# A change to a kernel

A Trainium2 kernel in Tile. Each change is traced through the code before it is run; then its result is given, and at the end why.

## The inputs

From the reference program:

~~~python
D_MODEL = 1024
BATCH = 1
SEQ = 512
DEPTH = 1
D_MIX = D_MODEL
C_CONV = D_MIX // 2
C_POOL = D_MIX - C_CONV
CONV_HEADS = 8
CONV_WIDTH = 31
POOL_WINDOWS = (2, 4, 8, 16)
N_POOL_GROUPS = len(POOL_WINDOWS)
POOL_GROUP = C_POOL // N_POOL_GROUPS
D_IN = 2 * C_CONV + C_POOL
D_FF = ((8 * D_MODEL // 3 + 255) // 256) * 256
RMS_EPS = 1e-6
LN_EPS = 1e-5
DEPTH_2 = 2
CHUNK = 64
Q_BLOCK = 128
N_A_LAYERS = DEPTH_2 // 2
N_B_LAYERS = DEPTH_2 - N_A_LAYERS
HEAD_DIM = 64
FOX_HEADS = D_MODEL // HEAD_DIM
DIFF_HEADS = D_MODEL // (2 * HEAD_DIM)
DIFF_V_DIM = 2 * HEAD_DIM
D_FF_2 = 2816
CONV_WIDTH_2 = 3
ROPE_THETA = 10000.0
RMS_EPS_2 = 1e-5
DN_ALPHA = (2 * DEPTH_2) ** 0.25
DN_BETA = (8 * DEPTH_2) ** -0.25
_drawn_inputs = setup_inputs
def setup_inputs(seed=0):
    out = dict(first_inputs(seed))
    for name, value in second_inputs(seed + 1).items():
        if name != "x":
            out[name + "_2"] = value
    return out
def setup_inputs(seed=0):
    import zlib
    import numpy as np
    out = dict(_drawn_inputs(seed))
    spreads = {}
    factors = {'b_in': 5.846, 'ln_b': 5.491, 'b_subln_g_2': 8.0, 'ffn_conv_b_2': 6.331}
    for name, (base, spread) in spreads.items():
        noise = np.random.default_rng([zlib.crc32(name.encode()), seed]).standard_normal(out[name].shape)
        drawn = base * np.exp(spread * noise) if base else spread * noise
        out[name] = __import__('jax').numpy.asarray(drawn.astype(out[name].dtype))
    for name, factor in factors.items():
        out[name] = (out[name] * factor).astype(out[name].dtype)
    return out
~~~

## The kernel

This version passes the check below. Parts that the changes do not touch are left out, as marked.

~~~python
import math
from contextlib import ExitStack, contextmanager
from functools import partial
from itertools import chain, cycle
import numpy as np
import concourse.bass as bass
import concourse.tile as tile
from concourse import mybir
from concourse._compat import with_exitstack
F32 = mybir.dt.float32
F32R = mybir.dt.float32r
BF16 = mybir.dt.bfloat16
# ... lines 13 to 17 left out
P = 128
S = 512
D = 1024
NT = S // P
KD = D // P
D_FF = 2816
NF = D_FF // P
# ... lines 25 to 27 left out
DIFF_HEADS = 8
# ... lines 29 to 34 left out
LEAD = 4
# ... lines 36 to 51 left out
        self.tiles, self.n = tiles, tiles[0].shape[1]
# ... lines 53 to 57 left out
class Half:
# ... lines 59 to 70 left out
    def mms(self, j, *tiles):
        self.fetch(j)
        for i in tiles:
            if i not in self.ps:
                self.ps[i] = self.net.acc.tile([P, 512], F32, name="ta", tag="acc")
            c = slice(i * P, (i + 1) * P)
            lh, ll = self.ops[j]
            self.net.mm3(self.ps[i], (lh[:, c], ll[:, c]), self.pieces[j], j == 0, j == self.kt - 1)
class Net:
    def __init__(self, ctx, tc, a):
        self.ctx, self.tc, self.nc, self.a = ctx, tc, tc.nc, a
        nc = self.nc
        pool = lambda name, bufs=1, **kw: ctx.enter_context(tc.tile_pool(name=name, bufs=bufs, **kw))
        self.const = pool("const")
        self.big = pool("big")
        self.raw = pool("raw", 2)
        self.wp = pool("wp", 4)
        self.rows = pool("rows", 2)
        self.sm = pool("sm", 4)
        self.dram = pool("dram", 1, space=DRAM)
# ... lines 91 to 93 left out
        self.xt = pool("xt")
        self.new_xt()
        self.ident = self.const.tile([P, P], F32, name="ident")
        self.vec = self.const.tile([P, V_N], F32, name="vec")
        self.mhalf = self.const.tile([P, NT], F32, name="mhalf")
# ... lines 99 to 112 stand in the diff
        return (self.nc.scalar.activation(hi, src, AF.Copy),
                (engine or self.nc.vector).tensor_tensor(lo, src, hi.bitcast(F32), op=ALU.subtract))
    def _sources(self):
        a = self.a
        def packed(w, n):
            for c in range(n):
                yield w[c], 2048
        def ffn(w):
            yield from packed(a[w + "_lead"], LEAD)
            yield from blocks(w)
# ... lines 123 to 137 stand in the diff
                j = 0
                while j < kt:
                    k = order[j]
                    n = min(4, kt - j)
                    yield w[k * P:(k + n) * P, half * 512:half * 512 + 512].rearrange("(k p) c -> p k c", p=P), n * 512
                    j += n
        seq = range(KD)
# ... lines 145 to 208 stand in the diff
            self.loaded += [lambda o=o: ([flat[:, o:o + 1024]], None) for o in range(0, n, 1024)]
            return True
        self.nc.sync.dma_start(out=flat, in_=src[:, :2048])
        two = None
        def begin():
            nonlocal two
            two = self.more.tile([P, 3, 512], F32, name="raw", tag="raw")
            self.nc.sync.dma_start(out=two[:, 0, :], in_=src[:, 2048:])
            return [flat[:, 1024:]], None
        self.nc.gpsimd.dma_start(out=raw[:, 0:4:2, :], in_=raw[:, 1:4:2, :], accum_op=ALU.add)
        def more():
            gp(two[:, 1, :], raw[:, 2, :], raw[:, 1, :], op=ALU.add)
            gp(two[:, 2, :], two[:, 1, :], two[:, 0, :], op=ALU.add)
            return [two[:, 1:3, :].rearrange("p s c -> p (s c)")], None
        self.loaded += [begin, more, lambda: ([flat[:, :1024]], None), lambda: ([two[:, 0, :]], None)]
        return True
    def _convert(self):
        while len(self.loaded) < LOAD_AHEAD and self._load():
            pass
# ... lines 228 to 234 stand in the diff
            for src in parts:
                n = math.prod(src.shape[1:])
# ... lines 237 to 252 stand in the diff
            for i in self.converted[-n]:
                es.enter_context(self.tc.issue_after(i.ins))
            yield
    def piece(self):
        while len(self.ready) < 1 + AHEAD and self._convert():
            pass
        return self.ready.pop(0)
# ... lines 260 to 263 left out
    def rstd(self, var, n, eps, scale=1.0):
        nc = self.nc
        t = self.sm.tile([P, NT], F32, name="rs_t", tag="rs_t")
        nc.vector.tensor_scalar(t[:, :n], var, scale, eps, op0=ALU.mult, op1=ALU.add)
# ... lines 268 to 270 left out
    def to_xt(self, y, i, affine=None):
        nc = self.nc
        for b in range(2):
# ... lines 274 to 281 left out
            last = self.split(self.xh[:, c[0], c[1]], self.xl[:, c[0], c[1]], pt)
# ... lines 283 to 340 left out
        self.nc.scalar.activation(g, b, AF.Copy, scale=ALPHA)
# ... lines 342 to 345 left out
    def turn(self, last=False, n=NT):
# ... lines 347 to 357 left out
    def f_tile(self, ps, piece, t0=0, t1=S):
        wh, wl = piece
# ... lines 360 to 362 left out
    def f_phase(self, chunks, evac, lead=2):
        new = lambda: self.acc.tile([P, S], F32, name="fa", tag="acc")
# ... lines 365 to 372 left out
        for c, tiles in head:
# ... lines 374 to 379 left out
    def sums(self, g, new, tmp, zs):
        A, B = slice(0, 4), slice(4, 8)
        t, u = slice(0, 256), slice(256, 512)
        here = lambda k, q: (self.xh[:, k, q], self.xl[:, k, q])
        gp = self.nc.gpsimd.tensor_tensor
        for x, (k, q) in zip(tmp, ((A, t), (A, u), (B, t), (B, u))):
            h, l = here(k, q)
            gp(x, h.bitcast(F32), l.bitcast(F32), op=ALU.add)
        b11, b12, b21, b22 = tmp
        ops = ((b11, b22, ALU.add), (b11, b12, ALU.add), (b21, b22, ALU.add), (b21, b11, ALU.subtract), (b12, b22, ALU.subtract))
        n, z = len(zs), {}
        def add(m):
            if m < len(ops):
                z[m] = zs[m % n]()
                x, y, op = ops[m]
                gp(z[m], x, y, op=op)
        for m in range(n):
            add(m)
        g.update({2: here(A, t), 5: here(B, u), 1: new(1), 6: new(6), 7: new(7), 4: here(B, t), 3: here(A, u)})
        for m, i in enumerate((1, 6, 7, 4, 3)):
            yield
            self.split(*g[i], z[m])
            add(m + n)
    def fast_chunk(self, g, done, apart):
        nc = self.nc
        w0, w1, w2 = [self.piece() for _ in range(3)]
        part = lambda w, h: tuple(x[:, 512 * h:512 * h + 512] for x in w)
        r1, a22, r3, r4, r2, a11 = part(w0, 0), part(w0, 1), part(w1, 0), part(w1, 1), part(w2, 0), part(w2, 1)
        def product(ps, w, b, first=True, **kw):
# ... lines 409 to 419 left out
        on, kw = dict(first=False, skip_group_check=True), dict(skip_group_check=True)
# ... lines 421 to 425 left out
        with self.tc.high_priority(offset=250):
# ... lines 427 to 429 left out
        with self.tc.high_priority(offset=250):
# ... lines 431 to 447 left out
        for half, tail in enumerate((2, tail)):
# ... lines 449 to 477 left out
    def block1_mix(self, g):
        nc, tc, a = self.nc, self.tc, self.a
        with ExitStack() as es:
# ... lines 481 to 494 left out
            with tc.manual_schedule(engines={mybir.EngineType.PE, mybir.EngineType.Activation, mybir.EngineType.DVE}):
                junk = cva[:, 0:2, :].rearrange("p a b -> p (a b)")
                norm = lambda i: (self.yp.tile([P, D], F32, name="y", tag="y"), self.rms_stat(i, junk))
                scale = lambda i, yr: self.rms_scale(i, g, *yr)
                n0, n1 = norm(0), norm(1)
                scale(0, n0)
                scale(1, n1)
# ... lines 502 to 505 left out
                scale(2, n2)
                self._convert()
                n3 = norm(3)
                self.to_xt(n2[0], 2)
                scale(3, n3)
# ... lines 511 to 516 stand in the diff
            nc.gpsimd.dma_start(out=inv, in_=a["inv"].rearrange("p (g c) -> p g c", c=16))
            wpr = ta()
            nc.gpsimd.dma_start(out=wpr.rearrange("p (g c) -> p g c", c=P), in_=a["w_pool"].rearrange("g p c -> p g c"))
            wph = one.tile([P, 512], F32R, name="wph")
            wpl = one.tile([P, 512], F32R, name="wpl")
            with tc.issue_after(last[0].ins), tc.issue_after(last[1].ins):
                self.split(wph, wpl, wpr)
            w = lambda c, j: self.v(V_WDW + c * TAPS + j)
            tw = [one.tile([P, 4 * TAPS], F32R, name=f"tw{e}") for e in "hl"]
            with tc.issue_after(last[0].ins), tc.issue_after(last[1].ins):
                self.split(*tw, self.v(V_WDW, 4 * TAPS))
            diag = {}
            def diagonals(c):
                dh = tmp.tile([P, NPE[c], P], F32R, name="dh", tag="dh", bufs=1)
                dl = tmp.tile([P, NPE[c], P], F32R, name="dl", tag="dl", bufs=1)
                with tc.issue_after(last[0].ins), tc.issue_after(last[1].ins):
                  for j in range(NPE[c]):
                    q = c * TAPS + j
                    nc.scalar.activation(dh[:, j, :], self.ident, AF.Copy, scale=tw[0].bitcast(F32)[:, q:q + 1])
                    nc.scalar.activation(dl[:, j, :], self.ident, AF.Copy, scale=tw[1].bitcast(F32)[:, q:q + 1])
                diag[c] = dh, dl
            def glu(c, pa, pb):
# ... lines 539 to 541 left out
                nc.vector.scalar_tensor_tensor(u[:, PAD:], pa, self.v(V_BIN + c), sg, op0=ALU.add, op1=ALU.mult)
# ... lines 543 to 547 left out
            def conv(c, u):
                part = tmp.tile([P, S], F32, name="part", tag="part")
# ... lines 550 to 598 left out
            def evac(c, pa, pb):
                c = IN_ORDER[c]
                behind()
                if c < 4:
# ... lines 603 to 605 left out
                    waiting.append(partial(conv_pe, c, uh, ul, *conv(c, u)))
                else:
                    for q, ps in enumerate((pa, pb)):
                        i = 2 * (c - 4) + q
                        with tc.high_priority(offset=400):
                            p = next(ps_)
                            nc.scalar.activation(p[:, 16:], ps, AF.Identity, bias=self.v(V_BIN + 8 + i))
                            waiting.append(partial(pool_pe, *pool_group(i, p)))
            self.f_phase(6, evac, lead=1)
            behind()
            def conv_norm():
                norm = []
                for i in range(NT):
# ... lines 619 to 627 left out
                    nc.vector.tensor_scalar(n, pt, mv[:, 0:1], r, op0=ALU.subtract, op1=ALU.mult)
                    norm.append(n)
                for c in range(4):
# ... lines 631 to 634 left out
                    nc.scalar.activation(z, pt.rearrange("p a b -> p (a b)"), AF.Silu, bias=self.v(V_LNB + c), scale=self.v(V_LNG + c))
                    self.split(*ysel(c), z)
            conv_norm()
            g = self.row(R_FFN)
            def out(i, half, ps):
                x = self.X[:, i, half * 512:(half + 1) * 512]
                nc.vector.tensor_tensor(x, ps, x, op=ALU.add)
                if half:
# ... lines 643 to 648 stand in the diff
            pool, self.fz = (fs.enter_context(self.tc.tile_pool(name=n, bufs=1)) for n in ("sums", "fz"))
            self.f_phase(LEAD, evac)
            rows = lambda r: hT[:, r:r + 2, :].rearrange("p a (b c) -> p (a b) c", c=256)
            tmp = [rows(NF - KD + 2 * i) for i in range(4)]
            zs = [lambda i=i: rows(LEAD + 2 * i) for i in range(5)]
            new = lambda n: tuple(pool.tile([P, 4, 256], F32R, name=f"g{n}{e}") for e in "hl")
            b = {}
            with self.behind(3), self.tc.issue_after(self.powed.ins):
                for _ in self.sums(b, new, tmp, zs):
# ... lines 658 to 663 stand in the diff
                    ps = {}
# ... lines 665 to 685 stand in the diff
        self.hp.append(es.enter_context(self.tc.tile_pool(name="hp", bufs=6, reuse_waits="tile")))
# ... lines 687 to 693 stand in the diff
        def mms(ps, a, ca, b, cb, start, stop, tiles=(0, 1), **kw):
            for i in tiles:
                c, d = slice(256 * ca + i * P, 256 * ca + i * P + P), slice(512 * cb, 512 * cb + 512)
                self.mm3(ps[i], (a[0][:, c], a[1][:, c]), (b[0][:, d], b[1][:, d]), start, stop, **kw)
        def add(i, half, ps, op=ALU.add, begin=False):
            x = self.X[:, i, 512 * half:512 * half + 512]
            if begin:
                first(x, ps, op)
            else:
                TT(x, x, ps, op=op)
        def run(fetch, products, tail, wait=False):
            ops = []
            for g in range(G):
                while len(ops) < min(G, g + 1 + FETCH):
                    ops.append(fetch(len(ops)))
                if g < G - tail:
# ... lines 710 to 716 left out
            for f in products:
                for g in range(G - tail, G):
                    f(g, *ops[g])
                f(None)
        def product(ps, a, ca, b, cb, begin, then):
            kw = {} if begin else on
            def f(g, *ops):
                if g is None:
                    then()
                else:
                    mms(ps, ops[a], ca, ops[b], cb, begin and g == 0, g == G - 1, **kw)
            return f
        def fetch1(g):
            if g + 1 < G:
                self.ahead.append(self.pair(hT, g + 1))
            return *self.ahead.pop(0), self.piece(), self.piece()
        def end1():
            for i in (0, 1):
                add(i, 0, R[i], begin=True)
        def end2():
            for i in (0, 1):
                add(i, 0, W[i])
        def end3():
            for i in (0, 1):
# ... lines 741 to 759 stand in the diff
                done(i)
        self.pinned.enter_context(self.tc.manual_schedule(engines={mybir.EngineType.PE}))
        self.biases()
        run(fetch2, [product(R, 0, 1, 1, 0, False, end5), product(Q, 0, 0, 1, 1, False, end6)], 2)
# ... lines 764 to 774 stand in the diff
            mms(R, *third(g), False, False, **on)
        for g in range(G - tail, G):
            third(g)
        if not last:
            self.new_xt()
        for i in (0, 1):
            if self.turns:
                self.turn(n=1)
# ... lines 783 to 789 stand in the diff
        with ExitStack() as es:
            pool = lambda name, bufs=1: es.enter_context(tc.tile_pool(name=name, bufs=bufs))
            hT = pool("hT").tile([P, NF, S], F32, name="hT")
            tmp = pool("fft", 2)
            self.more = pool("more", 2)
            self.hp = [pool("early", 2)]
            def evac(c, pg, pu):
                s = tmp.tile([P, S], F32, name="sg", tag="sg")
# ... lines 798 to 803 stand in the diff
                self.turns.append(partial(self.to_xt, self.X[:, i, :], i))
            self.down(es, hT, lambda x, ps, op: nc.vector.tensor_tensor(x, x, ps, op=op), done)
    def residual(self, g, b, n):
        nc = self.nc
        def out(i, half, ps):
            x = self.X[:, i, half * 512:(half + 1) * 512]
            nc.vector.scalar_tensor_tensor(x, x, ALPHA, ps, op0=ALU.mult, op1=ALU.add)
            if half:
                self.ln_xt(i, g, b, n)
        return out
    def conv_ffn(self, layer, last):
        nc, tc, a = self.nc, self.tc, self.a
        with ExitStack() as es:
            pool = lambda name, bufs=1: es.enter_context(tc.tile_pool(name=name, bufs=bufs))
            hT = pool("hT").tile([P, NF, S], F32, name="hT")
# ... lines 819 to 821 left out
            def tapped(m, ps, t):
                w = lambda j: self.v(V_CW + (layer * 44 + m) * 3 + j)
                nc.scalar.activation(t, ps, AF.Identity, bias=self.v(V_CB + layer * 44 + m), scale=w(2))
                nc.vector.scalar_tensor_tensor(t[:, 1:], ps[:, :S - 1], w(1), t[:, 1:], op0=ALU.mult, op1=ALU.add)
                nc.vector.scalar_tensor_tensor(t[:, 2:], ps[:, :S - 2], w(0), t[:, 2:], op0=ALU.mult, op1=ALU.add)
                return t
            def evac(c, pg, pv):
                g = tapped(c, pg, hT[:, c, :])
                v = tapped(NF + c, pv, tmp.tile([P, S], F32, name="tv", tag="tv"))
# ... lines 831 to 836 stand in the diff
            if last:
                self.pinned.close()
    def scores_mask(self, pool, name):
        nc = self.nc
# ... lines 841 to 847 left out
    def projections(self, done):
        for m in range(len(done)):
            piece = self.piece()
            ps = self.acc.tile([P, S], F32, name="pj", tag="acc")
            for k in range(KD):
                c = slice(k * P, (k + 1) * P)
                self.mm3(ps, (piece[0][:, c], piece[1][:, c]), (self.xh[:, k, :], self.xl[:, k, :]), k == 0, k == KD - 1)
                if k == KD - 1:
                    done[m](m // 2, ps)
                yield
    def fast_projections(self, done, g):
        for m in range(8):
            yield from self.fast_chunk(g, lambda e, ps: done[e](m, ps), False)
# ... lines 861 to 868 left out
    def places(self, pool):
        t = {}
        def new(n):
            if n == 1:
                return tuple(pool.tile([P, 4, 256], F32R, name=f"g{n}{e}") for e in "hl")
            if not t:
                t[0] = self.big.tile([P, 4, 4, 256], F32R, name="g67", tag="X")
            return tuple(t[0][:, 2 * (n - 6) + e] for e in range(2))
        return new
    def paired(self, pool, src, scale=1.0, query=False, bufs=2):
# ... lines 879 to 897 left out
    def fox(self):
        nc, tc, a = self.nc, self.tc, self.a
        with ExitStack() as es:
            pool = lambda name, bufs=1: es.enter_context(tc.tile_pool(name=name, bufs=bufs))
            self.more = pool("more")
            one = pool("fox")
            two = pool("fox2", 2)
# ... lines 905 to 908 left out
            def v_out(i, half, ps):
                src = ps.rearrange("p (j e d) -> p j e d", e=2, d=64)
                dst = va[:, 4 * half:4 * half + 4, i]
                hi, lo = dst[:, :, 0:4:3, :], dst[:, :, 1:3, :]
                self.split(hi, lo, src)
            self.fz = two
            sums, g = None, {}
            def lhs_v(k, half):
                nonlocal sums
                if k == 4 and not half:
                    self.spill()
                    f32 = lambda tag, c: two.tile([P, c], F32, name="sum", tag=tag)[:, :1024].rearrange("p (a b) -> p a b", b=256)
                    sums = self.sums(g, self.places(one), [f32(tag, 1024) for tag in ("qh", "qh", "kh", "kh")], [partial(f32, "p", 1280)] * 2)
                    next(sums)
                elif half and k in (1, 3, 5):
                    with self.behind(1):
# ... lines 925 to 930 stand in the diff
            wfl = one.tile([P, P], F32R, name="wfl")
            self.split(wfh, wfl, wf)
            H = FOX_HEADS
            ps = self.wk.tile([P, S], F32, name="pf", tag="wk")
            for k in range(KD):
                c = slice(k * H, (k + 1) * H)
                self.mm3(ps[:H, :], (wfh[:, c], wfl[:, c]), (self.xh[:, k, :], self.xl[:, k, :]), k == 0, k == KD - 1)
            z = two.tile([H, S], F32, name="fz", tag="o")
            nc.scalar.activation(z, ps[:H, :], AF.Identity, bias=self.vec[:H, V_BF:V_BF + 1])
            e = two.tile([H, S], F32, name="fe", tag="o")
            nc.vector.scalar_tensor_tensor(e, z, -1.0, z, op0=ALU.mult, op1=ALU.max)
            nc.scalar.activation(e, e, AF.Exp, scale=-1.0)
            nc.scalar.activation(e, e, AF.Ln, bias=1.0)
            nc.vector.tensor_scalar(z, z, 0.0, None, op0=ALU.min)
            nc.vector.tensor_tensor_scan(z, z, e, 0.0, op0=ALU.add, op1=ALU.subtract)
            cd = self.dram.tile([H, S], F32, name="cd")
            nc.gpsimd.dma_start(out=cd, in_=z)
            for _ in sums:
                pass
            qs, ks, cbs = {}, {}, {}
            def q_done(j, ps):
                qs[j] = self.paired(two, ps, -0.125, True, bufs=2)
            def k_done(j, ps):
                ks[j] = self.paired(two, ps, bufs=2)
# ... lines 955 to 974 left out
            def turn(p):
                for blocks, off in groups:
# ... lines 977 to 980 left out
                    n = len(blocks) * P
                    self.split(pT[:, 0, off:off + n], pT[:, 1, off:off + n], t[:, :n])
            cols = ((0, 0, 512), (128, 512, 384), (256, 1152, 256), (256, 896, 256))
            def values(u):
# ... lines 985 to 990 left out
                if e == 0:
                    o_[j] = two.tile([P, S], F32, name="o", tag="o")
                o = o_[j]
                r, q = slice(64 * e, 64 * e + 64), slice(64 - 64 * e, 128 - 64 * e)
                nc.scalar.activation(o[r, :], po[q, :], AF.Copy)
                nc.vector.tensor_tensor(o[r, :], po[r, :], o[r, :], op=ALU.add)
                if e == 1:
                    vj = va[:, j].rearrange("p a b c -> p (a b c)")
                    self.split(vj[:, :S], vj[:, S:], o)
            steps = self.fast_projections([q_done, k_done], g)
            go = lambda n: [next(steps, None) for _ in range(n)]
            go(56)
            self.low = nc.gpsimd
# ... lines 1004 to 1009 stand in the diff
                    values(u - 1)
                go(3)
                turn(p)
                go(7)
# ... lines 1014 to 1017 left out
            def lhs(k, half):
# ... lines 1019 to 1021 left out
            self.t_phase(KD, lhs, self.residual(g, b, 0), pin=True)
    def diff(self):
        nc, tc, a = self.nc, self.tc, self.a
        with ExitStack() as es:
            pool = lambda name, bufs=1: es.enter_context(tc.tile_pool(name=name, bufs=bufs))
            one = pool("diff")
            two = pool("diff2", 2)
# ... lines 1029 to 1036 left out
            nc.vector.tensor_tensor(ld, lp[:, 0:4:2, :], lp[:, 1:4:2, :], op=ALU.mult)
            ls = one.tile([P, 2], F32, name="ls")
            nc.vector.tensor_reduce(ls, ld, axis=AX.X, op=ALU.add)
            nc.scalar.activation(ls, ls, AF.Exp)
            nlam = one.tile([P, 1], F32, name="lam")
            nc.vector.tensor_tensor(nlam, ls[:, 1:2], ls[:, 0:1], op=ALU.subtract)
            nc.vector.tensor_scalar(nlam, nlam, LAMBDA_INIT, None, op0=ALU.subtract)
            sub = one.tile([P, 1], F32, name="sub")
            nc.vector.tensor_scalar(sub, self.v(V_SUB), 1.0 - LAMBDA_INIT, None, op0=ALU.mult)
            def v_out(i, half, ps):
                nc.scalar.activation(vt[:, i, half * 512:(half + 1) * 512], ps, AF.Copy)
            def rope(ps):
                z = two.tile([P, S], F32, name="z", tag="z")
                nc.scalar.activation(z, ps, AF.Copy)
                zs = two.tile([P, S], F32, name="zs", tag="zs")
                for h in range(4):
                    o = (h ^ 1) * 32
                    nc.sync.dma_start(out=zs[h * 32:h * 32 + 32, :], in_=z[o:o + 32, :])
                nc.vector.tensor_tensor(zs, zs, cs[:, 1, :], op=ALU.mult)
                nc.vector.tensor_tensor(z, z, cs[:, 0, :], op=ALU.mult)
                nc.vector.tensor_tensor(z, z, zs, op=ALU.add)
# ... lines 1058 to 1063 stand in the diff
            def k_done(h, ps):
                ks[h] = self.paired(two, rope(ps), bufs=3)
            def scores(h, qb):
                n = (qb + 1) * P
                ex, su = [], []
                for e in range(2):
# ... lines 1070 to 1072 left out
                    p = two.tile([P, S], F32, name="p", tag=f"p{e}", bufs=2 if e else 3)
                    sm = self.sm.tile([P, 1], F32, name="se", tag="se")
                    nc.scalar.activation(p[:, :n], sc[:, :n], AF.Exp, bias=nm, accum_out=sm)
                    ex.append(p)
                    su.append(sm)
# ... lines 1078 to 1082 left out
                nc.vector.scalar_tensor_tensor(r, su[0], nlam, r, op0=ALU.mult, op1=ALU.mult)
                nc.vector.scalar_tensor_tensor(ex[0][:, :n], ex[1][:, :n], r, ex[0][:, :n], op0=ALU.mult, op1=ALU.add)
                return ex[0]
            def turn(qb, p):
# ... lines 1087 to 1090 left out
                at = two.tile([P, S], F32, name="at", tag="at", bufs=3)
# ... lines 1092 to 1103 left out
                on = two.tile([P, NT, P], F32, name="on", tag="on", bufs=1)
                nc.vector.tensor_tensor(on, po, rs.unsqueeze(2).to_broadcast([P, NT, P]), op=ALU.mult)
                return on
            def finish(h, on):
# ... lines 1108 to 1110 left out
                nc.scalar.activation(oT[:, h, :], t, AF.Copy, scale=sub)
            def lhs(k, half):
                self.split(self.xh[:, k, :], self.xl[:, k, :], oT[:, k, :])
                return self.xh[:, k, :], self.xl[:, k, :]
            out = Half(self, KD, partial(lhs, half=0))
            def begin():
                while out.done < EARLY:
                    if out.done < finished[0]:
                        for i in (0, 1):
                            out.mms(out.done, i)
                            yield
                        out.done += 1
                    else:
                        yield
            finished = [0]
            self.low = nc.gpsimd
            steps = chain(self.projections([q_done, k_done] * 8), begin())
            go = lambda n: [next(steps, None) for _ in range(n)]
            go(40)
            units = [(h, qb) for h in range(DIFF_HEADS) for qb in range(NT)]
            N = len(units)
            p, at, po, on = {}, {}, {}, {}
# ... lines 1133 to 1138 stand in the diff
                go(1)
                if n < N:
                    at[n] = turn(units[n][1], p.pop(n))
                go(1)
                m = n - 1
                if 0 <= m < N:
                    h, qb = units[m]
                    if qb == 0:
                        po[h] = self.acc.tile([P, NT, P], F32, name="po", tag="acc")
                    values(h, qb, at.pop(m), po[h])
                    if qb == NT - 1:
                        on[m] = h, normed(h, po.pop(h))
                go(1)
                if m - 2 in on:
                    finish(*on.pop(m - 2))
# ... lines 1154 to 1156 left out
            def lhs1(k, half):
                return self.xh[:, k, :], self.xl[:, k, :]
            g, b = self.row(R_AG + 1), self.row(R_AB + 1)
            self.t_phase(KD, lhs1, self.residual(g, b, 2), pin=True, begun=out)
# ... lines 1161 to 1174 left out
def tile_net(ctx: ExitStack, tc: tile.TileContext, a: dict):
# ... lines 1176 to 1181 left out
    n.conv_ffn(1, True)
def _pack(w, cols):
    c = w[:, np.asarray(cols)].reshape(KD, P, -1, 2, P)
    return np.ascontiguousarray(c.transpose(2, 1, 3, 0, 4)).reshape(-1, P, 2 * D)
# ... lines 1186 to 1191 stand in the diff
    v = v.reshape(v.shape[:-1] + (-1, P))
    return np.moveaxis(v, -1, 0)
def layout(i):
    f = np.float32
    z = {k: np.ascontiguousarray(v) for k, v in i.items()}
    a = {}
    a["x"] = z["x"].reshape(S, D)
    pairs = [(c * P, 512 + c * P) for c in range(4)] + [(1024 + c * P, 1024 + (c + 1) * P) for c in (0, 2)]
    a["w_in"] = _pack(z["w_in"][0], _tiles(*[o for c in IN_ORDER for o in pairs[c]]))
    a["w_pool"] = z["w_pool"][0]
    a["w_out"] = z["w_out"][0]
    gu = np.concatenate([z["w_gate"][0], z["w_up"][0]], axis=1)
    pairs = _tiles(*[o for c in range(NF) for o in (c * P, D_FF + c * P)])
# ... lines 1205 to 1217 stand in the diff
        for base in (0, D):
            for e in range(2):
                cols.append(base + e * 512 + h * 64 + np.arange(64))
    a["w_dqk"] = _pack(np.concatenate([bq, kv[:, :D]], axis=1), np.concatenate(cols))
    a["w_kv_v"] = np.ascontiguousarray(kv[:, D:])
    a["b_w_out_2"] = z["b_w_out_2"][0]
    a["b_lambda_2"] = z["b_lambda_2"][0].reshape(1, 4, 64)
    bf = np.zeros((P, 1), f)
    bf[:FOX_HEADS, 0] = z["a_b_f_2"][0]
    vec = [
        _per_part(z["b_in"][0]), _per_part(z["b_dw"][0]), _per_part(z["ln_g"][0]), _per_part(z["ln_b"][0]), _per_part(z["s_pool"][0]),
        _per_part(z["w_dw"][0]).transpose(0, 2, 1).reshape(P, -1),
        _per_part(z["ffn_conv_w_2"]).transpose(0, 1, 3, 2).reshape(P, -1),
        _per_part(z["ffn_conv_b_2"]).reshape(P, -1),
        z["b_subln_g_2"][0].reshape(P, 1), bf,
        *[_per_part(z[k][l]) for n, l in (("attn", 0), ("ffn", 0), ("attn", 1)) for k in (f"ln_{n}_g_2", f"ln_{n}_b_2")],
    ]
    a["vec"] = np.ascontiguousarray(np.concatenate(vec, axis=1))
    a["rows"] = np.ascontiguousarray(np.stack([
        z["g_mix"][0], z["g_ffn"][0], z["g_final"], *z["ln_attn_g_2"], *z["ln_attn_b_2"], *z["ln_ffn_g_2"], *z["ln_ffn_b_2"]]))
    a["ident"] = np.eye(P, dtype=f)
    n = np.arange(P)
    a["mask_fox"] = np.where(n[None, :] <= n[:, None], 0.0, BIG).astype(f)
    a["mask_diff"] = np.where(n[None, :] < (n[:, None] // 64 + 1) * 64, 0.0, -BIG).astype(f)
    a["inv"] = np.tile(np.concatenate([f(1.0) / np.minimum(np.arange(16) + 1, w).astype(f) for w in WINDOWS]), (P, 1)).astype(f)
# ... lines 1243 to 1261 left out
~~~

## The check

Each version is built for the chip and then run in the instruction-level simulator with its race detector on. The run must end, and the outputs must be finite and agree with the reference within bounds. A version can fail by a data race, a semaphore race, a deadlock, NaN or inf, wrong values, a read of memory that it has not written, or a refusal by the build. The simulator fills memory that was never written with NaN and refuses most reads of bytes that still belong to an earlier tile. Tile gives a tile its slot at its first write; tiles of one tag take their slots in the order in which the code first writes them, while other ready work may be reordered; a deadlock over slots is found when the kernel is built. The race detector takes semaphore waits and drains, with what follows from them, as order. Queue order serves between TensorE's matmuls and transposes, except in the row-tile case below; on another engine it does not order a compute instruction's write after an earlier compute instruction's read, whatever the distance. It also counts as data races, when nothing orders them, two engines on one PSUM bank and 32-partition quadrant, reads included; two matmuls from different row tiles of one tiling mode into one bank and quadrant; and two Pool instructions in which different Q7 cores both read or both write the same 16 partitions, the cores being counted from each operand's start partition. A wait on an engine's compute instruction covers its earlier compute instructions. Most reads of SBUF or PSUM bytes last written under another tensor's name are refused, padding included.

## Change 1, to the kernel above

~~~diff
--- before.py
+++ after.py
@@ -99,14 +99,29 @@
         nc.vector.memset(self.mhalf, -0.5)
         self.sources, self.loaded, self.ready = self._sources(), [], []
         self.later, self.turns, self.pinned, self.converted = [], [], ExitStack(), []
-        self.firsts = self.units = -1
-        self.seconds = 0
+        self.units = -1
+        self.mixes, self.steps = {}, []
         self.boost, self.lacks, self.low = BOOST, None, None
     def new_xt(self):
         self.xh, self.xl = (Rows([self.xt.tile([P, KD // 2, S], F32R, name=f"x{n}{i}", tag=f"x{n}{i}") for i in range(2)]) for n in "hl")
-    def new_holds(self):
-        t = [self.xt.tile([P, KD // 2, S], F32, name=f"hold{n}", tag=n) for n in ("xh1", "xl1", "xh0")]
-        self.hold = lambda g, n=1: t[(g - 1) % 11 // 4][:, (g - 1) % 11 % 4:(g - 1) % 11 % 4 + n, :]
+    def mixed(self, n):
+        w = self.a["narrow"][n]
+        b11, b21, b12, b22 = (w[i] for i in range(4))
+        L = NF // 2 * 512
+        t = self.dram.tile([4, P, L], F32, name=f"mixed{n}", tag=f"mixed{n}")
+        t1, t4, t2, t3 = (t[i] for i in range(4))
+        self.mixes[n] = w, t
+        def begin():
+            for d, b in ((t1, b12), (t3, b22), (t2, b22), (t4, b21)):
+                self.nc.scalar.dma_start(out=d, in_=b)
+        def add(*pairs):
+            for d, b in pairs:
+                for o in range(0, L, L // 4):
+                    c = slice(o, o + L // 4)
+                    self.nc.gpsimd.dma_start(out=d[:, c], in_=b[:, c], accum_op=ALU.add)
+        self.steps = [begin, partial(add, (t1, b11), (t3, b12)), partial(add, (t2, t1)), partial(add, (t4, t2))]
+    def mix(self):
+        self.steps.pop(0)()
     def v(self, col, n=1):
         return self.vec[:, col:col + n]
     def split(self, hi, lo, src, engine=None):
@@ -123,15 +138,20 @@
         def blocks(w):
             for c in range(a[w].shape[0]):
                 yield a[w][c], 0
-        def halves(w):
-            for g in range(NF // 2):
-                yield w[2 * g * P:(2 * g + 2) * P].rearrange("(k p) c -> p k c", p=P), "first"
-            blocks = w.rearrange("(g k p) c -> p g k c", k=2, p=P)
-            yield blocks[:, 0], "begin"
-            for g in range(1, NF // 2, 2):
-                yield blocks[:, g:g + 2], "second"
-            for g in range(-1, NF // 2, 2):
-                yield range(max(g, 0), g + 2), "third"
+        def halves(n):
+            G = NF // 2
+            assert not self.steps
+            b, t = self.mixes[n]
+            of = lambda x, g, m: x[:, g * 512:(g + m) * 512].rearrange("p (m c) -> p m c", c=512)
+            for g in range(G):
+                yield [(slice(0, 2), b[0:2, :, g * 512:g * 512 + 512].rearrange("s p c -> p s c")),
+                       (slice(2, 4), t[0:2, :, g * 512:g * 512 + 512].rearrange("s p c -> p s c"))], 4
+            for g in range(0, G, 2):
+                m = min(2, G - g)
+                yield [(slice(0, 2 * m, 2), of(t[2], g, m)), (slice(1, 2 * m, 2), of(b[3], g, m))], 2 * m
+            for g in range(0, G, 4):
+                m = min(4, G - g)
+                yield [(slice(0, m), of(t[3], g, m))], m
         def rows(w, order):
             kt = len(order)
             for half in range(2):
@@ -145,64 +165,33 @@
         yield from packed(a["w_in"], 6)
         yield from rows(a["w_out"], MIX_ORDER)
         yield from ffn("w_ffn")
-        yield from halves(a["w_down"])
+        yield from halves(0)
         yield from rows(a["w_v"], seq)
         yield from blocks("w_qk")
         yield from rows(a["a_w_out_2"], seq)
         yield from ffn("w_conv0")
-        yield from halves(a["ffn_w_out_2"][0])
+        yield from halves(1)
         yield from rows(a["w_kv_v"], seq)
         yield from packed(a["w_dqk"], 8)
         yield from rows(a["b_w_out_2"], seq)
         yield from ffn("w_conv1")
-        yield from halves(a["ffn_w_out_2"][1])
+        yield from halves(2)
     def _load(self):
         src, n = next(self.sources, (None, 0))
         if src is None:
             return False
-        if n == "third":
-            self.loaded.append(lambda: ([self.hold(src[0], len(src)).rearrange("p a b -> p (a b)")], None))
-            return True
         new = lambda pool: pool.tile([P, 4, 512], F32, name="raw", tag="raw")
-        if n in ("first", "begin", "second"):
+        if isinstance(src, list):
             self.units += 1
             raw = new((self.raw, self.more)[self.units % 2])
-        else:
-            raw = new(self.raw)
+            for at, part in src:
+                self.nc.sync.dma_start(out=raw[:, at], in_=part)
+            flat = raw.rearrange("p s c -> p (s c)")
+            self.loaded += [lambda o=o: ([flat[:, o:min(o + 1024, 512 * n)]], None) for o in range(0, 512 * n, 1024)]
+            return True
+        raw = new(self.raw)
         flat = raw.rearrange("p s c -> p (s c)")
-        gp, sub = self.nc.gpsimd.tensor_tensor, dict(op=ALU.subtract)
-        if n == "first":
-            self.nc.sync.dma_start(out=raw.rearrange("p (k s) c -> p k (s c)", k=2), in_=src)
-            g = self.firsts = (self.firsts + 1) % (NF // 2)
-            def sums():
-                t2 = self.hold(g)[:, 0] if g else raw[:, 3]
-                with self.summing(g):
-                    gp(raw[:, 1], raw[:, 1], raw[:, 0], **sub)
-                    gp(t2, raw[:, 3], raw[:, 1], **sub)
-                    self.summed = gp(raw[:, 3], t2, raw[:, 2], **sub)
-                return [raw[:, 1:4:2]], None
-            self.loaded += [lambda: ([raw[:, 0:4:2]], None), sums]
-            return True
-        if n == "begin":
-            self.nc.sync.dma_start(out=raw[:, 0:2].rearrange("p a b -> p (a b)"), in_=src[:, 0])
-            self.nc.sync.dma_start(out=raw[:, 2], in_=src[:, 1, 512:])
-            def begin():
-                t2 = self.hold(0)[:, 0]
-                gp(t2, raw[:, 1], raw[:, 0], **sub)
-                gp(t2, raw[:, 2], t2, **sub)
-                return [t2, raw[:, 2]], lambda: gp(t2, t2, raw[:, 0], **sub)
-            self.loaded.append(begin)
-            return True
-        if n == "second":
-            self.nc.sync.dma_start(out=raw[:, 0:4:2], in_=src[:, :, 0, :512])
-            self.nc.sync.dma_start(out=raw[:, 1:4:2], in_=src[:, :, 1, 512:])
-            for e in range(2):
-                g = self.seconds = self.seconds % (NF // 2 - 1) + 1
-                def two(g=g, e=e):
-                    t2 = self.hold(g)[:, 0]
-                    return [t2, raw[:, 2 * e + 1]], lambda: gp(t2, t2, raw[:, 2 * e], **sub)
-                self.loaded.append(two)
-            return True
+        gp = self.nc.gpsimd.tensor_tensor
         if n:
             dst = flat[:, :n] if len(src.shape) == 2 else raw[:, :n // 512, :]
             self.nc.sync.dma_start(out=dst, in_=src)
@@ -228,7 +217,7 @@
         if not self.loaded:
             return False
         with self.tc.high_priority(offset=self.boost):
-            parts, then = self.loaded.pop(0)()
+            parts, _ = self.loaded.pop(0)()
             wh = self.wp.tile([P, 1024], F32R, name="wh", tag="wh")
             wl = self.wp.tile([P, 1024], F32R, name="wl", tag="wl")
             o = 0
@@ -237,16 +226,8 @@
                 dst = [w[:, o:o + n] if len(src.shape) == 2 else w[:, o:o + n].rearrange("p (a b) -> p a b", b=src.shape[2]) for w in (wh, wl)]
                 self.converted.append(self.split(*dst, src, self.low))
                 o += n
-            if then:
-                then()
         self.ready.append((wh, wl))
         return True
-    @contextmanager
-    def summing(self, g=1):
-        with ExitStack() as es:
-            if g:
-                es.enter_context(self.tc.issue_after(self.summed.ins))
-            yield
     @contextmanager
     def behind(self, n):
         with ExitStack() as es:
@@ -511,6 +492,8 @@
                 last = self.to_xt(n3[0], 3)
                 self._convert()
                 self._convert()
+            self.mixed(0)
+            self.mix()
             yp = [one.tile([P, 4, S], F32R, name=f"yp{j}") for j in range(2)]
             ysel = lambda k: (self.xh[:, k, :], self.xl[:, k, :]) if k < 4 else (yp[0][:, k - 4, :], yp[1][:, k - 4, :])
             inv = one.tile([P, 4, 16], F32, name="inv")
@@ -643,6 +626,7 @@
                     y = self.yp.tile([P, D], F32, name="y", tag="y")
                     self.rms(i, g, y)
                     self.turns.append(partial(self.to_xt, y, i))
+            self.mix()
             self.t_phase(KD, lambda k, half: ysel(k), out, order=MIX_ORDER, tail=8, pin=True)
     def wide(self, hT, evac):
         with ExitStack() as fs:
@@ -658,6 +642,8 @@
                     pass
             with self.tc.manual_schedule(engines={mybir.EngineType.PE}):
                 for c in range(LEAD, NF):
+                    if self.steps and c in (LEAD + 1, LEAD + 5):
+                        self.mix()
                     if c == NF - 1:
                         self.operands = 0
                         self.ahead = [self.pair(hT, 0)]
@@ -665,21 +651,25 @@
                     for _ in self.fast_chunk(b, ps.__setitem__, True):
                         pass
                     evac(c, ps[0], ps[1])
-    def operand(self, src):
+    def operand(self, src, negative=False):
         self.operands += 1
         hp = self.hp[0 if self.operands % 8 in (1, 2) else 1]
         h = hp.tile([P, S], F32R, name="hh", tag="hh")
         l = hp.tile([P, S], F32R, name="hl", tag="hl")
         w = math.prod(src.shape[1:])
         view = lambda x: x[:, :w] if len(src.shape) == 2 else x[:, :w].rearrange("p (a b) -> p a b", b=256)
-        _, last = self.split(view(h), view(l), src)
+        if negative:
+            self.nc.scalar.activation(view(h), src, AF.Copy, scale=-1.0)
+            last = self.nc.vector.scalar_tensor_tensor(view(l), src, -1.0, view(h).bitcast(F32), op0=ALU.mult, op1=ALU.subtract)
+        else:
+            _, last = self.split(view(h), view(l), src)
         if 4 < self.operands <= 4 + NT:
             self.gains(last)
         return h, l
     def pair(self, hT, g):
         a1, a2 = hT[:, 2 * g, :], hT[:, 2 * g + 1, :]
         with self.behind(3):
-            self.nc.vector.tensor_tensor(a1[:, 256:], a1[:, 256:], a2[:, 256:], op=ALU.add)
+            self.nc.vector.tensor_tensor(a1[:, 256:], a1[:, 256:], a2[:, 256:], op=ALU.subtract)
         return self.operand(a1), self.operand(a2)
     def down(self, es, hT, first, done, last=False):
         nc, G = self.nc, NF // 2
@@ -687,7 +677,6 @@
         t, u = slice(0, 256), slice(256, 512)
         TT = nc.vector.tensor_tensor
         bank = lambda pool, tag: [pool.tile([P, 512], F32, name="dn", tag=tag) for _ in range(2)]
-        self.new_holds()
         R, W, Q, V = bank(self.wk, "wk"), bank(self.wk, "wk"), bank(self.acc, "acc"), bank(self.acc, "acc")
         on = dict(skip_group_check=True)
         operand = self.operand
@@ -741,19 +730,18 @@
                 add(2 + i, 1, Q[i], begin=True)
         def end4():
             for i in (0, 1):
-                add(2 + i, 0, V[i], ALU.subtract, True)
+                add(2 + i, 0, V[i], begin=True)
         self.boost = 0
         run(fetch1, [product(R, 0, 0, 2, 0, True, end1), product(Q, 0, 1, 3, 0, True, end3),
                      product(W, 1, 0, 2, 1, True, end2), product(V, 1, 1, 3, 1, True, end4)], 1, True)
         def fetch2(g):
             a1, a2 = hT[:, 2 * g, :], hT[:, 2 * g + 1, :]
             TT(a1[:, u], a1[:, u], a1[:, t], op=ALU.subtract)
-            with self.summing():
-                nc.gpsimd.tensor_tensor(a1[:, t], a2[:, t], a1[:, u], op=ALU.subtract)
+            nc.gpsimd.tensor_tensor(a1[:, t], a2[:, t], a1[:, u], op=ALU.add)
             return operand(a1), self.piece()
         def end5():
             for i in (0, 1):
-                add(i, 1, R[i], begin=True)
+                add(i, 1, R[i], ALU.subtract, True)
         def end6():
             for i in (0, 1):
                 add(i, 1, Q[i])
@@ -764,11 +752,10 @@
         ops, tail = {}, 8 if last else 5
         def third(g):
             if g not in ops:
-                m = 2 if g else 1
+                m = min(2, G - g)
                 s2, s3 = hT[:, 2 * g:2 * g + 2 * m:2, u], hT[:, 2 * g + 1:2 * g + 2 * m:2, u]
-                with self.summing():
-                    nc.gpsimd.tensor_tensor(s3, s3, s2, op=ALU.subtract)
-                x, w = operand(s3), self.piece()
+                nc.gpsimd.tensor_tensor(s3, s3, s2, op=ALU.add)
+                x, w = operand(s3, True), self.piece()
                 ops.update({g + e: (x, e, w, e) for e in range(m)})
             return ops[g]
         for g in range(G - tail):
@@ -783,7 +770,7 @@
             for g in range(G - tail, G):
                 mms(R, *ops[g], False, g == G - 1, (i,), **on)
             for half in (0, 1):
-                add(2 + i, half, R[i])
+                add(2 + i, half, R[i], (ALU.add, ALU.subtract)[half])
             done(2 + i)
     def block1_ffn(self):
         nc, tc, a = self.nc, self.tc, self.a
@@ -798,6 +785,8 @@
                 nc.scalar.activation(s, pg, AF.Silu)
                 nc.vector.tensor_tensor(hT[:, c, :], pu, s, op=ALU.mult)
             self.wide(hT, evac)
+            self.mixed(1)
+            self.mix()
             g = self.row(R_FINAL)
             def done(i):
                 self.rms(i, g, self.X[:, i, :], self.rows.tile([P, D], F32, name="row", tag="row"))
@@ -831,6 +820,9 @@
                 nc.scalar.activation(g, g, AF.Silu)
                 nc.gpsimd.tensor_tensor(g, g, v, op=ALU.mult)
             self.wide(hT, evac)
+            if not last:
+                self.mixed(2)
+                self.mix()
             g, b = self.row(R_FG + layer), self.row(R_FB + layer)
             done = partial(self.ln_last, g=g, b=b) if last else partial(self.ln_xt, g=g, b=b, n=1)
             self.down(es, hT, lambda x, ps, op: nc.vector.scalar_tensor_tensor(x, x, ALPHA, ps, op0=ALU.mult, op1=op), done, last)
@@ -925,6 +917,7 @@
                         next(sums)
                 return self.xh[:, k, :], self.xl[:, k, :]
             self.t_phase(KD, lhs_v, v_out, tail=2, head=4)
+            self.mix()
             wf = one.tile([P, P], F32, name="wf")
             nc.gpsimd.dma_start(out=wf, in_=a["w_f"])
             wfh = one.tile([P, P], F32R, name="wfh")
@@ -1004,6 +997,8 @@
             go(16)
             p = scores(0)
             for u in range(16):
+                if u in (4, 8):
+                    self.mix()
                 nxt = scores(u + 1) if u < 15 else None
                 go(4)
                 if u:
@@ -1058,6 +1053,7 @@
                 return z
             self.t_phase(KD, lambda k, half: (self.xh[:, k, :], self.xl[:, k, :]), v_out, tail=2, head=4)
             self.rest(self.turned[1])
+            self.mix()
             qs, ks, ri = {}, {}, {}
             def q_done(h, ps):
                 qs[h] = self.paired(two, rope(ps), 0.125, True, bufs=3)
@@ -1133,6 +1129,8 @@
             for n in range(2):
                 p[n] = scores(*units[n])
             for n in range(N + 1 + 2 + 1):
+                if n in (8, 16):
+                    self.mix()
                 go(1)
                 if n + 2 < N:
                     p[n + 2] = scores(*units[n + 2])
@@ -1186,6 +1184,9 @@
 def _blocks(w):
     b = w.reshape(-1, P, 4, 512)[:, :, [2, 0, 2, 3, 1], :]
     return np.ascontiguousarray(b).reshape(-1, P, 5 * 512)
+def _quarters(w):
+    b = w.reshape(NF // 2, 2, P, 2, 512).transpose(3, 1, 2, 0, 4)
+    return np.ascontiguousarray(b).reshape(4, P, NF // 2 * 512)
 def _tiles(*starts):
     return np.concatenate([np.arange(s, s + P) for s in starts])
 def _per_part(v):
@@ -1205,13 +1206,12 @@
     for name, w in (("w_ffn", gu), ("w_conv0", z["ffn_w_in_2"][0]), ("w_conv1", z["ffn_w_in_2"][1])):
         w = _pack(w, pairs)
         a[name + "_lead"], a[name] = w[:LEAD], _blocks(w[LEAD:])
-    a["w_down"] = z["w_down"][0]
+    a["narrow"] = np.stack([_quarters(w) for w in (z["w_down"][0], *z["ffn_w_out_2"])])
     aw = z["a_w_in_2"][0]
     a["w_qk"] = _blocks(_pack(aw, _tiles(*[o for c in range(8) for o in (c * P, D + c * P)])))
     a["w_v"] = np.ascontiguousarray(aw[:, 2 * D:3 * D])
     a["w_f"] = np.ascontiguousarray(aw[:, 3 * D:].reshape(KD, P, FOX_HEADS).transpose(1, 0, 2)).reshape(P, P)
     a["a_w_out_2"] = z["a_w_out_2"][0]
-    a["ffn_w_out_2"] = z["ffn_w_out_2"]
     kv, bq = z["kv_w_2"], z["b_w_q_2"][0]
     cols = []
     for h in range(DIFF_HEADS):
~~~

### Trace

1. The diff, hunk by hunk.
 - `Net.__init__`: drops `firsts`/`seconds`, adds `mixes`, `steps`.
 - `new_holds` goes (xt tags). `mixed(n)` adds a DRAM tile [4, P, 5632] with ACT-queue copies and accumulating Pool DMAs. `mix()` pops one step.
 - `halves(n)` reads `narrow` and the mixed tile: 11 + 6 + 3 loads.
 - `_sources` and `_load`: list sources go to `raw`/`more`, cut into pieces of at most 1024.
 - `_convert`: no `then`; `summing` removed.
 - `mix` calls in block1_mix, wide, block1_ffn, conv_ffn, fox, diff.
 - `operand(negative)`, `pair` (subtract), signs in `end4`, `end5`, fetch2, and the last adds.
 - `third`: groups start at g=0 with `m = min(2, G - g)`.
 - `_quarters`, `narrow` in layout.

2. Layout. `_quarters` reshapes to (g,k,p,half,c) and transposes to (half,k,p,g,c). The first index is 2·half+k, so 0..3 are B11, B21, B12, B22, as `b11, b21, b12, b22 = (w[i] ...)` unpacks them. The tile holds t1, t4, t2, t3 at 0..3. Loads take `t[0:2]` (t1, t4), `t[2]` (t2), `t[3]` (t3). Names and indices agree.

3. Are the sums right? t1=B12+B11, t3=B22+B12, t2=B22+t1, t4=B21+t2. On the token side S1=A21-A22 from `pair`, S2=S1-A11 from fetch2, `a1[:, t]`=A12+S2. In third, s3=A22+S2=A21-A11, negated to S3=A11-A21.
 Winograd with A12, A22, B21, B12 negated gives C11=A11B11+A12B21, C12=-(A11B11+S2t2)+S1t1+(A12+S2)B22, C21=A11B11+S2t2+S3t3+A22t4, and C22=-(A11B11+S2t2+S3t3)+S1t1.
 R holds A11B11, then +S2t2, then +S3t3. `end1` adds it to C11, `end5` subtracts it from C12, and `(ALU.add, ALU.subtract)[half]` adds it to C21 and subtracts it from C22. Q holds S1t1, which `end3` puts in C22; with (A12+S2)B22 added it goes to C12 by `end6`. V=A22t4 is added to C21, W to C11. All four quadrants close.

4. Operand negation. `activation(view(h), src, AF.Copy, scale=-1.0)` gives h=-s. The STT gives s·(-1)-h, the residual. Both are SBUF operands, and each engine's form appears elsewhere in the kernel. `last` is bound in both branches.

5. Step timing. For layer 0, `begin` and the first add come in block1_mix, the others at c=5 and c=9 of wide. `halves(0)` is entered only after the 18 block loads, near c=21, so `assert not self.steps` holds there. `mixed(1)` comes after wide: has `halves(0)` already started? At the last piece, `_convert` refills `loaded` before popping; the exact `AHEAD` and `LOAD_AHEAD` values are left out, but any read-ahead starts it earlier, and `b, t` are then local. fox runs three more mixes, at v and at u=4, 8. diff runs three likewise, at v and at n=8, 16. These two lists, of `mixed(1)` and `mixed(2)`, are empty before their wide.

6. DRAM writes. Could a load see a half-added tile? All accesses go through one DRAM tile, and the dependency tracking puts a completion wait between the copy, the accumulate and the read. The Trainium skill's DMA page warns that an accumulate beside another access of the same bytes loses data; the tracked waits cover the successive adds, and the four slices of one add are disjoint. Each slice row is 1408 elements, under the 2048 the same page gives for the inline compute unit.

7. Load shapes. First section: slots 0:2 and 2:4, n=4, two pieces for each of 11 g. Second: m=2 five times, then m=1 with slots 0:2:2 and 1:2:2, giving 2+2+2+2+2+1=11 pieces for 11 fetch2 calls. Third: m=4, 4, 3, giving 2048, 2048 and 1536 elements, so pieces 2+2+2=6; the last is 512 wide. The calls to `third` that fetch are at g=0,2,4,6,8,10, six in all. The counts match. The last slice, `hT[:, 21:22:2, u]`, stays inside NF=22.

8. Slots of the weight pieces in the third product. `self.wp = pool("wp", 4)` gives four slots each for tags `wh` and `wl`; one `self.piece()` takes one of each. How many pieces must be live together?
 - Not last: tail=5, so g=6..10 are kept: pieces (6,7), (8,9), (10), three. Before it was (5,6), (7,8), (9,10), also three.
 - Last: tail=8. `for g in range(G - tail)` consumes g=0,1,2 for both token tiles. `third(0)` covers (0,1); `third(2)` covers (2,3). Then `for g in range(G - tail, G): third(g)` runs g=3..10: g=3 is already in `ops`, while g=4,6,8,10 fetch (4,5), (6,7), (8,9), (10).
 The pieces still needed are (2,3), (4,5), (6,7), (8,9), (10): five. Before, g=0 stood alone, and the kept ones were (3,4), (5,6), (7,8), (9,10): four, exactly the pool. Shifting the grouping splits a pair at g=3.

9. Can a slot come free in time? The tail runs `for i in (0, 1):` and within it `for g in range(G - tail, G): mms(R, *ops[g], False, g == G - 1, (i,), **on)`. Piece (2,3) is read for g=3 by i=0 and again by i=1. Piece (10) is the fifth successive write of tag `wh` counting from (2,3), and of the four pieces before it (2,3) is the first that the PE order reads out. Its first write waits for the release of (2,3), which needs the i=1, g=3 matmul.
 The PE program order is fixed by `self.pinned.enter_context(self.tc.manual_schedule(engines={mybir.EngineType.PE}))`, closed in conv_ffn only after `down`. In that order i=0, g=10 stands before i=1, g=3. The matmul at i=0, g=10 needs the split of piece (10), whose slot needs i=1, g=3. That is a cycle.
 Could another slot serve? (4,5), (6,7) and (8,9) are also read at i=1, so all four slots are held. The release of (0,1) only lets (8,9) in.

10. Operand slots in the same tail. Five negated operands are live as well, on `hp` with six slots plus `early`. The operand count there is 22 for fetch1, 11 for fetch2, then 34..39. Number 34 (34%8=2) goes to early; 35..39 (residues 3,4,5,6,7) take five of the six hp slots. No cycle from these; the weight pieces decide it.

11. The xt tags. Without holds, `new_xt` follows the old xt tiles directly; their last readers are in wide, ahead of `down`'s matmuls, and the next writers are the `to_xt` turns. This closes.

12. Weighing. The algebra, the layout, the DRAM sums and the earlier layers' tails hold on the printed lines. The last conv_ffn, with tail=8, needs five live `wh`/`wl` pairs in a pool of four under a fixed PE order, on every schedule. The slot allocation should therefore find no progress when the kernel is built, before any simulation: a deadlock.

Verdict before the run: it deadlocks (chance of passing: 4 in 100).

### Result

The version deadlocked.

~~~text
DeadlockException: Deadlock detected!
Tile wh_18268 (needed by I-18270, InstActivation from kernel.py::128) is waiting for a slot of tag 'wh' (without tag= or offset=, a tile's tag is its name) of pool 'wp' (bufs=4); all of that tag's slots are held by wh_18156, wh_18223, wh_18244, wh_18259.
If the tiles on a line above must be live at the same time, raise bufs= for their tag or give some of them another tag.
  line 1258, in kernel: with tile.TileContext(nc, schedule_with_timeline_sim=False) as tc:
~~~

## Trying a fix

Steps 8 and 9 found this: `wh_18268` is likely piece (10) of the last layer, and `wh_18156`, `wh_18223`, `wh_18244`, `wh_18259` are (2,3) to (8,9). A tail of 7 starts on a pair boundary and needs no fifth slot in `wp`.

~~~diff
--- before.py
+++ after.py
@@ -750,5 +750,5 @@
         self.biases()
         run(fetch2, [product(R, 0, 1, 1, 0, False, end5), product(Q, 0, 0, 1, 1, False, end6)], 2)
-        ops, tail = {}, 8 if last else 5
+        ops, tail = {}, 7 if last else 5
         def third(g):
             if g not in ops:
~~~

With `G - tail` at 4, both token tiles finish (0,1) and (2,3) before the tail. It keeps (4,5), (6,7), (8,9) and (10): four pieces in four slots, and four operands instead of five. No space is added and each product stays in the same sum. The remaining risk is a fault that the build error hid, such as a race around the DRAM sums or the shared raw buffers. Chance of passing: 77 in 100.

The patched version passed the check.

The run confirms that a tail of 7 fits four slots of `wh` and `wl`; the patched version was not run on a chip. The patch cures the fault and keeps every part of the change. It gives up one group, g=3, of the second token tile's work behind the first tile's end. Grouping g=0 alone again, in `third` and in the third loads of `halves`, is another place to mend.

## Why change 1 failed

Pieces that both passes of the tail read must fit the pool's `bufs`, and a pair counts as soon as one of its two groups lies in the tail. The rule follows from `ops[g]` being reread for each i under the fixed PE order. Before the change g=0 stood alone, so the pairs started at odd g and the tail of 8 began on a boundary, at g=3. The tail of 5 keeps three pieces under either grouping.

On a chip. The build stops while the instructions are being ordered, so no program exists and nothing reaches a chip.

The trace in hindsight. The verdict before the run was right, and steps 8 and 9 decided it; both hold. Step 5 leaned on the left-out `AHEAD` and `LOAD_AHEAD`, and step 6 assumed tracked waits on the DRAM tile. The failing build got past `assert not self.steps`, which settles step 5; it does not settle step 6. The patched version, which keeps both the mixing steps and the signs of step 3, passed the check.

To carry over. When a change regroups paired tiles that a fixed-order tail rereads, count for each tail length the tiles whose range touches the tail, including one straddling its first index, and compare that with the pool's `bufs`.
